# A change to a kernel

A Trainium2 kernel in raw Bass. Each change is traced through the code before it is run; then its result is given, and at the end why.

## The inputs

From the reference program:

~~~python
D_MODEL = 1024
BATCH = 1
SEQ = 256
DEPTH = 2
CTX_LEN = 256
GRID_W = 64
HEAD_DIM = 64
D_CONV = 256
CONV_W = 3
H_NA = 6
WIN_R_MAX = 8
WIN_C = 16
H_Q = 6
H_KV = 2
WINDOW = 128
BLK_Q = 128
ROPE_BASE = 10000.0
D_NA = H_NA * HEAD_DIM
D_SW = H_Q * HEAD_DIM
D_KV = H_KV * HEAD_DIM
D_MIX = D_CONV + D_NA + D_SW
N_BRANCH = 3
IN_COLS = 3 * D_CONV + 3 * D_NA + D_SW + 2 * D_KV + N_BRANCH * D_MODEL
N_GROUPS = 4
EXP_PER_GROUP = 8
N_EXPERTS = N_GROUPS * EXP_PER_GROUP
TOP_K = 2
D_EXPERT = 256
MOE_BLK = 256
EPS = 1e-6
NEG_INF = -1e30
kernel_name = "hybrid_conv_natten_swa_hmoe_dit"
_drawn_inputs = setup_inputs
def setup_inputs(seed: int = 0) -> dict:
    key = jax.random.key(seed)
    ks = jax.random.split(key, 26)
    f32 = jnp.float32
    def nrm(k, shape, scale):
        return jax.random.normal(k, shape, f32) * scale
    w_branch = jnp.concatenate([
        nrm(ks[12], (DEPTH, D_CONV, D_MODEL), D_CONV ** -0.5),
        nrm(ks[13], (DEPTH, D_NA, D_MODEL), D_NA ** -0.5),
        nrm(ks[14], (DEPTH, D_SW, D_MODEL), D_SW ** -0.5)], axis=1)
    return {
        "x": nrm(ks[0], (BATCH, SEQ, D_MODEL), 1.0),
        "c": nrm(ks[1], (BATCH, D_MODEL), 1.0),
        "ctx": nrm(ks[2], (BATCH, CTX_LEN, D_MODEL), 1.0),
        "c_ctx": nrm(ks[3], (D_MODEL,), 1.0),
        "w_mod": nrm(ks[4], (DEPTH, D_MODEL, 6 * D_MODEL), 0.5 * D_MODEL ** -0.5),
        "b_mod": nrm(ks[5], (DEPTH, 6 * D_MODEL), 0.02),
        "g_attn": 1.0 + nrm(ks[6], (DEPTH, D_MODEL), 0.05),
        "g_ffn": 1.0 + nrm(ks[7], (DEPTH, D_MODEL), 0.05),
        "w_in": nrm(ks[8], (DEPTH, D_MODEL, IN_COLS), D_MODEL ** -0.5),
        "conv_w": nrm(ks[9], (DEPTH, CONV_W, D_CONV), CONV_W ** -0.5),
        "rpb": nrm(ks[10], (DEPTH, H_NA, 2 * WIN_R_MAX - 1, 2 * WIN_C - 1), 0.1),
        "sinks": nrm(ks[11], (DEPTH, H_Q), 0.5),
        "w_branch": w_branch,
        "w_o": nrm(ks[15], (DEPTH, D_MODEL, D_MODEL), D_MODEL ** -0.5),
        "w_rg": nrm(ks[16], (DEPTH, D_MODEL, N_GROUPS), D_MODEL ** -0.5),
        "b_rg": nrm(ks[17], (DEPTH, N_GROUPS), 0.01),
        "w_re": nrm(ks[18], (DEPTH, D_MODEL, N_EXPERTS), D_MODEL ** -0.5),
        "b_re": nrm(ks[19], (DEPTH, N_EXPERTS), 0.01),
        "w_e_gate": nrm(ks[20], (DEPTH, N_EXPERTS, D_MODEL, D_EXPERT), D_MODEL ** -0.5),
        "w_e_up": nrm(ks[21], (DEPTH, N_EXPERTS, D_MODEL, D_EXPERT), D_MODEL ** -0.5),
        "w_e_down": nrm(ks[22], (DEPTH, N_EXPERTS, D_EXPERT, D_MODEL), D_EXPERT ** -0.5),
        "g_final": 1.0 + nrm(ks[23], (D_MODEL,), 0.05),
    }
def setup_inputs(seed=0):
    import zlib
    import numpy as np
    out = dict(_drawn_inputs(seed))
    spreads = {}
    factors = {'rpb': 23.741, 'sinks': 40.637, 'b_rg': 28.707, 'b_re': 7.946}
    for name, (base, spread) in spreads.items():
        noise = np.random.default_rng([zlib.crc32(name.encode()), seed]).standard_normal(out[name].shape)
        drawn = base * np.exp(spread * noise) if base else spread * noise
        out[name] = __import__('jax').numpy.asarray(drawn.astype(out[name].dtype))
    for name, factor in factors.items():
        out[name] = (out[name] * factor).astype(out[name].dtype)
    return out
~~~

## The kernel

This version passes the check below. Parts that the changes do not touch are left out, as marked.

~~~python
from contextlib import ExitStack
import numpy as np
import concourse.bass as bass
from concourse import mybir
P = 128
D = 1024
KD = D // P
SEQ, CTX, DEPTH = 256, 256, 2
NTOK = SEQ + CTX
GRID_W, HD, D_CONV, CONV_W = 64, 64, 256, 3
H_NA, WIN_R_MAX, WIN_C = 6, 8, 16
H_Q, H_KV, WINDOW = 6, 2, 128
# ... lines 13 to 22 left out
DE = 256
# ... lines 24 to 26 left out
RPB_R, RPB_C = 2 * WIN_R_MAX - 1, 2 * WIN_C - 1
ROWS = SEQ // GRID_W
SCALE = HD ** -0.5
CW = 256
SLOTS = 6
# ... lines 32 to 37 left out
KU = 1
AHEAD = 4
# ... lines 40 to 83 left out
    c["thr"] = np.tile(np.arange(1, NBK) * CAP, (P, 1))
    return np.concatenate([c[n].astype(np.float32) for n in CONST_COLS], axis=1)
MOD_IN = [[(0, 2), (0, 4), (0, 3)], [(1, 2), (1, 4), (1, 3)]]
MOD_ROUTE = [[(0, 5), (1, 1), (1, 0)], [(1, 5)]]
MODS = [(0, 1), (0, 0)] + MOD_IN[0] + MOD_ROUTE[0] + MOD_IN[1] + MOD_ROUTE[1]
# ... lines 89 to 94 stand in the diff
        if l == 0:
            out += [("mod", 0, 4 * sec + j) for _, sec in MODS[:2] for j in range(4)]
        out += [("in", l, c) for c in IN_ORDER]
        out += [("mod", k, 4 * sec + j) for k, sec in MOD_IN[l] for j in range(4)]
        for n in range(4):
            out += [("gate", l, 3 * n + b) for b in range(3)] + [("branch", l, n)]
        out += [("wo", l, c) for c in range(4)]
        out += [("mod", k, 4 * sec + j) for k, sec in MOD_ROUTE[l] for j in range(4)]
# ... lines 103 to 110 stand in the diff
    if kind == "branch":
        return 3
    return PIECES.get((kind, index), 1)
STREAM = weight_stream()
AT = {key: j for j, key in enumerate(STREAM)}
LOADED = []
for _j, (_k, _l, _i) in enumerate(STREAM):
    LOADED.append((LOADED[_j - SLOTS] if _j >= SLOTS else 0) + 16 * pieces(_k, _i))
# ... lines 119 to 132 left out
SPLIT = []
for _l in range(DEPTH):
# ... lines 135 to 137 left out
    SPLIT += [("wo", _l, c) for c in range(4)]
AFTER = dict(zip(SPLIT, SPLIT[1:]))
BRANCH = [(0, 1), (2, 3, 4), (5, 6, 7)]
BRANCH_OF = [b for b, ks in enumerate(BRANCH) for _ in ks]
BRANCH_END = [ks[-1] for ks in BRANCH]
UNITS = KD // KU
# ... lines 144 to 147 left out
for _key in SPLIT:
    for _q in range(UNITS):
        _n += counted(_key, _q)
        UNIT_COUNT.append(_n)
OUTS = [proj_outputs(l) for l in range(DEPTH)]
# ... lines 153 to 165 left out
def steps(l):
    heads = [("na", h) for h in range(H_NA)] + [("win", g * 3 + h) for h in range(H_Q // H_KV) for g in range(H_KV)]
    return [(family, h, on_ctx) for on_ctx in ((False, True) if l < DEPTH - 1 else (False,)) for family, h in heads]
STEPS = [steps(l) for l in range(DEPTH)]
STEP0 = [0, len(STEPS[0])]
QT = [4, 2]
QN = [q * P for q in QT]
QT0 = [0, 4]
def lat_steps(l, s):
    return sum(not x[2] for k in range(l) for x in STEPS[k]) + sum(not x[2] for x in STEPS[l][:s + 1])
def width(l, s):
    family, _, on_ctx = STEPS[l][s]
    return (CTX if on_ctx else NTOK) + (family == "win")
SMALL = 16 * 6
def lin(i, first, per):
    return first if i is None else i * per + first
def program(nc, t, out):
    ctx = ExitStack()
    with ctx:
        def sb(name, shape, dt=F32):
            return ctx.enter_context(nc.sbuf_tensor(name, shape, dt))
        def rounded(name, shape):
            with nc.sbuf_tensor(name + "_r", shape, F32R) as view:
                pass
            return view, sb(name, shape)
        def sem(name):
            return ctx.enter_context(nc.semaphore(name))
        yd = nc.dram_tensor("expert_rows", (ROWS_D, D), F32, kind="Internal").ap()
        mod_rows = nc.dram_tensor("mod_rows", (DEPTH, 6, 2, D), F32, kind="Internal").ap()
        consts = sb("consts", [P, sum(CONST_COLS.values())])
        at, C = 0, {}
        for name, n in CONST_COLS.items():
            C[name] = consts[:, at:at + n]
            at += n
        ident = C["ident"]
        ring = sb("ring", [P, SLOTS, KD * CW])
# ... lines 202 to 209 stand in the diff
        strip_r, strip = rounded("strip", [P, H_NA, 6 * GRID_W])
        att_r, att = rounded("att", [P, 3 * 2 * 516 + 2048])
        cond = sb("cond", [P, 2, KD])
        cond_s = sb("cond_s", [P, 2, KD])
        cond32 = sb("cond32", [P, KD, 32])
        w_router = sb("w_router", [P, KD, NR])
        g_rows = sb("g_rows", [P, DEPTH, CW])
        f_mul = sb("f_mul", [P, KD, 2])
        f_add = sb("f_add", [P, KD, 2])
        sq = sb("sq", [P, 16])
        b_router = sb("b_router", [P, NR])
        sinks_bc = sb("sinks_bc", [P, H_Q])
        convw = sb("convw", [P, 2, CONV_W])
        stat = sb("stat", [P, 24])
        negmax = sb("negmax", [P, 3, 2])
        esum = sb("esum", [P, 3, 2])
        rsum = sb("rsum", [P, 3, 2])
        top_g = sb("top_g", [P, 4, 8])
        idx_g = sb("idx_g", [P, 4, 8], U32)
        top_e = sb("top_e", [P, 4, 8])
        idx_e = sb("idx_e", [P, 4, 8], U32)
        rt = sb("rt", [P, 64])
        slots_f = sb("slots_f", [P, 2, 4])
        slots_u = sb("slots_u", [P, 2, 4], U32)
        wts = sb("wts", [P, 2, 4])
        meta = sb("meta", [1, 1 + SPILL[0]], I32)
        def tile(n, k=1):
            return arena[:, n:n + k, :].rearrange("p a b -> p (a b)")
# ... lines 238 to 241 left out
        col_mul = sb("col_mul", [P, KD, 2])
        col_add = sb("col_add", [P, KD, 2])
        g_col = sb("g_col", [P, DEPTH, KD])
# ... lines 245 to 252 left out
        sel = [att_r[:, 1320 + 1024 * b:2344 + 1024 * b].rearrange("p (t s) -> p t s", t=4) for b in range(2)]
        sel_one = att[:, 3368:4392].rearrange("p (t s) -> p t s", t=4)
        sel_spill = arena_r[:, 8, 0:4 * CAP].rearrange("p (t s) -> p t s", t=4)
        sel_spill_one = arena[:, 9, 0:4 * CAP].rearrange("p (t s) -> p t s", t=4)
        sel_slot = sb("sel_slot", [P, 2, 4])
# ... lines 258 to 263 stand in the diff
        spill_y = tile(14, 2)[0:CAP, :]
        S = [att[:, 1032 * b:1032 * b + 1032].rearrange("p (t c) -> p t c", t=2) for b in range(3)]
        PT = [att[:, 3096 + 1024 * b:4120 + 1024 * b].rearrange("p (k q) -> p k q", k=4) for b in range(2)]
        hidT = [att[:, 4392 + 2 * P * b:4392 + 2 * P * (b + 1)].rearrange("p (k s) -> p k s", k=2) for b in range(2)]
        rev = strip[:, :, :].rearrange("p a b -> p (a b)")
        sig = [att[:, 512 * b:512 * b + 512] for b in range(6)]
        got = [[att[:, (2 * b + j) * D:(2 * b + j + 1) * D] for j in range(2)] for b in range(2)]
# ... lines 271 to 286 left out
        small_in = [sem(f"small_in{l}") for l in range(DEPTH)]
# ... lines 288 to 291 left out
        row_out = {key: sem(f"row_out{key[0]}_{key[1]}") for key in ((0, 2), (0, 4), (0, 3), (0, 5), (1, 2), (1, 5))}
        gate_a_in = [sem(f"gate_a_in{l}") for l in range(DEPTH)]
        gate_f_in = [sem(f"gate_f_in{l}") for l in range(DEPTH)]
# ... lines 295 to 299 left out
        f_x_dve = sem("f_x_dve")
        f_x_act = sem("f_x_act")
        hT_act = sem("hT_act")
        hT_dve = sem("hT_dve")
        h_rows = sem("h_rows")
# ... lines 305 to 310 stand in the diff
        mod_out = sem("mod_out")
        sq_done = sem("sq_done")
        ms_ready = sem("ms_ready")
        std_ready = sem("std_ready")
        ident_in = sem("ident_in")
# ... lines 316 to 350 left out
        branch_done = sem("branch_done")
# ... lines 352 to 357 left out
        wo_done = sem("wo_done")
# ... lines 359 to 391 left out
        spill_dma = [sem(f"spill_dma{l}") for l in range(DEPTH)]
        spill_out = [sem(f"spill_out{l}") for l in range(DEPTH)]
        spill_step = [sem(f"spill_step{l}") for l in range(DEPTH)]
# ... lines 395 to 405 left out
        def chunk(key):
            return ring[:, AT[key] % SLOTS, :].rearrange("p (k n) -> p k n", n=CW)
        def mod_chunk(key):
            return ring[:, AT[key] % SLOTS, :].rearrange("p (k n) -> p k n", n=D)
        def landed(eng, key, i=None):
            j = AT[key]
            eng.wait_ge(loaded[j % SLOTS], lin(i, LOADED[j], 16 * 3 * UNROLL // SLOTS))
# ... lines 413 to 429 left out
        def unit_read(u):
            kind, l, c = SPLIT[u // UNITS]
            if counted(SPLIT[u // UNITS], u % UNITS):
                return unit_done, UNIT_COUNT[u]
            if kind == "branch":
                return branch_done, 24 * l + 6 * c + 2 * BRANCH_OF[u % UNITS] + 2
            if kind == "in":
                return proj_done, last_out(l, c)
            if kind == "gate":
                return gate_done, 24 * l + 2 * c + 2
            return wo_done, 4 * QT0[l] + QT[l] * (c + 1)
        def split_ahead(split, key, following):
            if key:
                for q in range(AHEAD, UNITS):
                    split(key, q)
            if following:
                for q in range(AHEAD):
# ... lines 447 to 450 left out
        def out_place(l, what, c, arg):
            if what == "val":
                return vals[:, arg, (c - 6) * CW:(c - 5) * CW], CW
            n = NTOK if arg[1] >= T_NK else QN[l]
            return arena[:, arg[1], 0:n], n
        def small_loads(eng, l):
            for dst, src in (
# ... lines 458 to 463 left out
            ):
                eng.dma_start(dst, src).then_inc(small_in[l], 16)
        def load_rev(eng, l, heads=range(H_NA)):
            for r in range(2):
                for h in heads:
                    off = ((l * H_NA + h) * RPB_R + 5 - r) * RPB_C - 48
                    src = bass.AP(t["rpb"].tensor, off, [[1, GRID_W], [RPB_C, 6], [1, GRID_W]])
                    dst = rev[r * GRID_W:(r + 1) * GRID_W, h * 384:(h + 1) * 384]
                    eng.dma_start(dst.rearrange("p (j c) -> p j c", j=6), src).then_inc(rev_in, 16)
# ... lines 473 to 477 left out
        def _(sp):
            def released(key, i=None):
                kind, l, c = key
                if kind == "mod":
                    return mod_done, 4 * MOD_AT[(l, c // 4)] + c % 4 + 1
                if kind in ("in", "gate", "branch", "wo"):
                    return w_lo_ready, UNIT0[key] + UNITS
                done = {"eg": e_gate_done, "eu": e_up_done, "ed": down_done}[kind]
                return done, lin(i, E0[l] + c // 2 + 1, PPI)
            def load(j, i=None, e=None):
                kind, l, c = STREAM[j]
                dst = chunk(STREAM[j])
                if j >= SLOTS:
                    sp.wait_ge(*released(STREAM[j - SLOTS], i))
                done = loaded[j % SLOTS]
                if kind == "mod":
                    sec, j2 = divmod(c, 4)
                    src = t["w_mod"][l].rearrange("(p k) n -> p k n", k=KD)[:, 2 * j2:2 * j2 + 2, sec * D:(sec + 1) * D]
                    sp.dma_start(mod_chunk(STREAM[j]), src).then_inc(done, 16)
                elif kind in ("in", "gate"):
                    src = t["w_in"][l].rearrange("(p k) n -> p k n", k=KD)
                    if kind == "gate":
                        n, b = divmod(c, 3)
                        a = COL_G + b * D + n * CW
                        parts = [(0, a, CW)]
                    elif c <= 5:
                        parts = [(0, c * CW, CW)]
                    elif c == 6:
                        parts = [(0, COL_NV, CW)]
                    elif c == 7:
                        parts = [(0, COL_NV + CW, P), (P, COL_WV, P)]
                    else:
                        heads = [(0, 0), (0, 1), (1, 0), (1, 1)] if c == 8 else [(2, 0), (2, 1)]
                        parts = [(n * HD, COL_WQ + (g * 3 + tt) * HD, HD) for n, (tt, g) in enumerate(heads)]
                        if c == 9:
                            parts.append((P, COL_WK, P))
                    assert len(parts) == pieces(kind, c)
                    for to, fr, n in parts:
                        sp.dma_start(dst[:, :, to:to + n], src[:, :, fr:fr + n]).then_inc(done, 16)
                elif kind == "branch":
                    w = t["w_branch"][l][:, c * CW:(c + 1) * CW]
                    o2 = D_CONV + D_NA
                    sp.dma_start(dst[:, 0:5, :], w[0:o2].rearrange("(k p) n -> p k n", p=P)).then_inc(done, 16)
                    for g in range(2):
                        rows = w[o2 + g * 3 * HD:o2 + (g + 1) * 3 * HD]
                        sp.dma_start(dst[g * HD:(g + 1) * HD, 5:8, :],
                                     rows.rearrange("(t r) n -> r t n", r=HD)).then_inc(done, 16)
                elif kind == "wo":
                    src = t["w_o"][l].rearrange("(k p) n -> p k n", p=P)[:, :, c * CW:(c + 1) * CW]
                    sp.dma_start(dst, src).then_inc(done, 16)
                else:
# ... lines 529 to 534 stand in the diff
            j = 0
            for l in range(DEPTH):
                if l:
                    for tt in range(QT[0]):
                        sp.wait_ge(got_in[tt], 32)
                first = AT[("eg", l, 6)]
# ... lines 541 to 546 stand in the diff
                    for u in range(PPI):
                        for q, first in enumerate((6, 7, 6, 7, 4, 5)):
                            load(j, i, sp.snap(i * UNROLL + (2 * u + first)))
                            j += 1
                j = AT[("eg", l, 2 * TAIL + 2)]
                last = AT[("ed", l, NE - 1)]
# ... lines 553 to 555 left out
                sp.wait_ge(meta_ready, l + 1)
                n_spill = sp.value_load(meta[0:1, 0:1], min_val=0, max_val=SPILL[l])
                with sp.If(n_spill > 0):
                    with sp.Fori(0, SPILL[l]) as b:
                        with sp.If(b < n_spill):
                            e = sp.value_load(meta[0:1, bass.ds(b + 1, 1)], min_val=0, max_val=NE - 1)
                            sp.wait_ge(spill_step[l], b * 12 + 1)
                            for dst, name in ((spill_gu[0], "w_e_gate"), (spill_gu[1], "w_e_up"),
                                              (spill_d, "w_e_down")):
                                w = t[name][l][bass.ds(e, 1)].rearrange("a r n -> (a r) n")
                                sp.dma_start(dst, w.rearrange("(p k) n -> p (k n)", p=P)).then_inc(spill_dma[l], 16)
        @block.gpsimd
        def _(pool):
# ... lines 569 to 573 left out
            def mod_bias():
                pool.memset(modr[:, :, :, :], 0.0).then_inc(bias_zero, 1)
                pool.wait_ge(bias_zero, 1)
                for l in range(DEPTH):
                    for s in range(2):
                        src = t["b_mod"][l].rearrange("(a j n) -> j a n", a=6, j=4)
                        pool.dma_start(modr[s:P:32, l, :, :], src).then_inc(bias_in, 16)
            def ffn_scale_rows():
                pool.memset(g_rows[:, :, :], 0.0).then_inc(g_rows_zero, 1)
                pool.wait_ge(g_rows_zero, 1)
                for l in range(DEPTH):
# ... lines 585 to 595 left out
            def zero_rows():
                zero = att[:, 0:D]
# ... lines 598 to 615 left out
            def merge(l):
# ... lines 617 to 622 left out
                for pair in range(4):
                    for half in range(2):
                        pool.wait_ge(gated, 24 * l + 6 * pair + 2 + half + 1)
                        pool.tensor_tensor(mT[:, 2 * pair + half, 0:n], sig[half][:, 0:n], sig[2 + half][:, 0:n], ALU.add)\
                            .then_inc(m_begun, 1)
                    for half in range(2):
                        pool.wait_ge(m_begun, 8 * l + 2 * pair + half + 1)
                        pool.wait_ge(gated, 24 * l + 6 * pair + 4 + half + 1)
                        m = mT[:, 2 * pair + half, 0:n]
                        pool.tensor_tensor(m, m, sig[4 + half][:, 0:n], ALU.add).then_inc(m_ready, 1)
            def residual(l):
                for c in range(4):
                    for tt in range(QT[l]):
                        r = c * QT[l] + tt
                        pool.wait_ge(upd_ready, 4 * QT0[l] + r + 1)
                        x = X[:, tt, c * CW:(c + 1) * CW]
                        pool.tensor_tensor(x, x, upd[r % 4], ALU.add).then_inc(x_attn, 1)
            def combine(l):
# ... lines 641 to 643 left out
                for tt in range(QT[l]):
# ... lines 645 to 655 left out
            for l in range(DEPTH):
                conv(l)
                rows_out(l, 2)
                if l:
                    pool.wait_ge(y_gated, QT0[1])
# ... lines 661 to 665 left out
                if l == 0:
                    pool.wait_ge(branch_done, 24)
# ... lines 668 to 678 left out
        def _(pe):
            mm, turn = nc.tensor.matmul, nc.tensor.transpose
            def mod(l, sec, j2):
# ... lines 682 to 686 left out
                landed(pe, ("mod", l, 4 * sec + j2))
                w = mod_chunk(("mod", l, 4 * sec + j2))
                for k in (0, 1):
                    for q in range(4):
                        ins = mm(banks[32 * q:32 * q + 32, mod_bank(l, sec), 0:CW], cond32[:, 2 * j2 + k, :],
                                 w[:, k, q * CW:(q + 1) * CW], start=j2 == 0 and k == 0, stop=j2 == 3 and k == 1)
                ins.then_inc(mod_done, 1)
            def turn_h(l):
                pe.wait_ge(f_col_ready, 2 * (l + 1))
                for tt in range(QT[l]):
                    pe.wait_ge(f_x_dve, QT0[l] + tt + 1)
                    pe.wait_ge(f_x_act, QT0[l] + tt + 1)
# ... lines 699 to 729 left out
            def split_units(key, outs, sides, done, rows=None):
                for q in range(UNITS):
                    u = UNIT0[key] + q
                    pe.wait_ge(w_lo_ready, u + 1)
                    if rows is not None:
# ... lines 735 to 750 left out
            def val_sides(buf, kk, k, tt):
                hh, hl = (h[:, k, tt * P:(tt + 1) * P] for h in (h_hi, h_lo))
                return (hh, w_hi[:, buf, kk, :]), (hl, w_hi[:, buf, kk, :]), (hh, w_lo[:, buf, kk, :])
            def project(l):
# ... lines 755 to 761 left out
                for c in IN_ORDER:
                    mine = [(o, arg) for o, (what, ch, arg) in enumerate(OUTS[l]) if what in ("chan", "val") and ch == c]
                    if c in IN_TILES:
                        ns = {half: NTOK if tn >= T_NK else QN[l] for _, (half, tn) in mine}
                        split_units(("in", l, c), [(bank(o)[:, 0:ns[half]], half) for o, (half, _) in mine],
                                    chan_sides(ns), proj_done, (h_lo_ready, KD * l) if c == 0 else None)
                    else:
                        split_units(("in", l, c), [(bank(o)[:, 0:CW], tt) for o, tt in mine], val_sides, proj_done)
# ... lines 770 to 790 left out
            def scores(l, s, part):
# ... lines 792 to 801 left out
                for b in range(2):
                    for e in range(2):
                        family, h, _ = STEPS[l][s + e]
# ... lines 805 to 822 left out
            def attend(l, s):
# ... lines 824 to 829 left out
                for q in range(n):
                    for e in range(2):
                        family, h, _ = STEPS[l][s + e]
# ... lines 833 to 855 left out
            def merge(l):
# ... lines 857 to 859 left out
                def bank(pair, r):
                    q = 12 * pair + r
# ... lines 862 to 868 left out
                for pair in range(4):
                    for b in range(3):
                        split_units(("gate", l, 3 * pair + b), [(bank(pair, 2 * b + half), half) for half in range(2)],
                                    chan_sides({0: n, 1: n}), gate_done)
                    for k in range(KD):
                        u = UNIT0[("branch", l, pair)] + k
                        b = BRANCH_OF[k]
                        if k == BRANCH[b][0]:
                            outs = [bank(pair, 6 + 2 * b + half) for half in range(2)]
# ... lines 878 to 880 left out
                        for half in range(2):
                            wh, wl = (w[:, u % AHEAD, 0, half * P:(half + 1) * P] for w in (w_hi, w_lo))
                            for p_, (wt, y) in enumerate(((wh, yh), (wh, yl), (wl, yh))):
                                ins = mm(outs[half], wt, y, start=k == BRANCH[b][0] and p_ == 0,
                                         stop=k == BRANCH[b][-1] and p_ == 2)
                            if k == BRANCH[b][-1]:
                                ins.then_inc(branch_done, 1)
                        if k != BRANCH[b][-1]:
                            ins.then_inc(unit_done, 1)
            def out_proj(l):
                for c in range(4):
                    outs = []
                    for tt in range(QT[l]):
                        r = c * QT[l] + tt
                        if r >= 8:
                            pe.wait_ge(upd_ready, 4 * QT0[l] + r - 7)
                        outs.append((banks[:, r % 8, 0:CW], tt))
                    split_units(("wo", l, c), outs, val_sides, wo_done, (m_lo_ready, 8 * l) if c == 0 else None)
            def route(l):
# ... lines 900 to 908 left out
                for tt in range(QT[l]):
                    ins = turn(banks[:, 2, tt * NR:(tt + 1) * NR], lgT[:, tt * P:(tt + 1) * P], ident[0:NR, 0:NR])
                ins.then_inc(lg_done, 1)
            def ranks(l):
                pe.wait_ge(pick_ready, l + 1)
                nt = QT[l]
# ... lines 915 to 923 left out
            def pick_x(l, picked, k, out):
                for tt in range(QT[l]):
                    for h in (th_hi, th_lo):
                        ins = mm(out, h[:, tt, k * P:(k + 1) * P], picked[:, tt, :],
                                 start=tt == 0 and h is th_hi, stop=tt == QT[l] - 1 and h is th_lo)
                return ins
            def widen(x, bank, ws):
                for k in range(KD):
                    for e, w in enumerate(ws):
                        ins = mm(banks[e * CAP:(e + 1) * CAP, bank, 0:DE], x[:, k, e * CAP:(e + 1) * CAP],
                                 w[:, k * DE:(k + 1) * DE], start=k == 0, stop=k == KD - 1)
# ... lines 935 to 937 left out
                    ins = turn(banks[:, H_BANK, k * P:k * P + n], hid[b][0:n, k::2], ident[0:n, 0:n])
                return ins
            def down(rows, ws):
                for half in range(2):
# ... lines 942 to 955 stand in the diff
                    pe.wait_ge(sel_ready, lin(i, n + 1, PPI // 2))
                if 4 * n + q >= 2:
                    pe.wait_ge(xeT_ready, lin(i, 4 * n + q - 1, 2 * PPI))
                for kk in range(2):
                    ins = pick_x(l, sel[n % 2], 2 * q + kk, banks[:, X_BANK + q % 2, kk * SEQ:(kk + 1) * SEQ])
                ins.then_inc(xe_turned, 1)
            def first_x(l):
                n = Q0[l]
                nt = QT[l]
                pe.wait_ge(sel_ready, n + 1)
                picked = sel[n % 2]
                for k in range(KD):
# ... lines 968 to 970 left out
                    for tt in range(nt):
                        if k == 0:
                            pe.wait_ge(th_hi_ready, QT0[l] + tt + 1)
                        mm(banks[:, k, 0:SEQ], th_hi[:, tt, k * P:(k + 1) * P], picked[:, tt, :], start=tt == 0, stop=False)
                for tt in range(nt):
                    pe.wait_ge(th_lo_ready, QT0[l] + tt + 1)
# ... lines 977 to 980 left out
            def step_gu(l, p, i=None):
                n = E0[l] + p
                ws = pair("eg", l, p, i)
# ... lines 984 to 988 left out
                widen(x, G_BANK, ws).then_inc(e_gate_done, 1)
                ws = pair("eu", l, p, i)
                if n:
                    pe.wait_ge(hid_ready, lin(i, n, PPI))
                widen(x, U_BANK, ws).then_inc(e_up_done, 1)
            def step_h(l, p, i=None):
                n = E0[l] + p
                if n:
                    pe.wait_ge(hidT_ready, lin(i, n, PPI))
                pe.wait_ge(hid_ready, lin(i, n + 1, PPI))
                hold()
# ... lines 1000 to 1006 stand in the diff
                down(hidT[n % 2], ws).then_inc(down_done, 1)
            def pair_step(l, p, i=None):
                d = p // 2 + 1
                ahead = p % 2 == 0 and d < NQUAD
# ... lines 1011 to 1031 left out
            def spill(l):
# ... lines 1033 to 1035 left out
                with pe.If(n_spill > 0):
                    with pe.Fori(0, SPILL[l]) as b:
                        with pe.If(b < n_spill):
                            step = spill_step[l]
                            pe.wait_ge(step, b * 12 + 3)
# ... lines 1041 to 1043 left out
                            ins.then_inc(step, 1)
                            pe.wait_ge(step, b * 12 + 6)
                            pe.wait_ge(spill_dma[l], b * 48 + 48)
                            widen(xeT[0], G_BANK, [spill_gu[0]])
                            widen(xeT[0], U_BANK, [spill_gu[1]]).then_inc(step, 1)
                            pe.wait_ge(step, b * 12 + 9)
# ... lines 1050 to 1056 stand in the diff
                if l == 0:
                    pe.wait_ge(ident_in, 16)
                    for j2 in range(4):
                        mod(0, 1, j2)
                        if j2 in (1, 2):
# ... lines 1062 to 1081 left out
                pe.wait_ge(upd_ready, 4 * QT0[l] + 3 * QT[l])
                for j2 in range(4):
                    mod(*MOD_ROUTE[l][0], j2)
                pe.wait_ge(upd_ready, 4 * (QT0[l] + QT[l]))
# ... lines 1086 to 1099 left out
        def _(act):
# ... lines 1101 to 1116 left out
            def ffn_squares(l, c):
                for tt in range(QT[l]):
                    act.wait_ge(x_attn, 4 * QT0[l] + c * QT[l] + tt + 1)
                    at = slice(c * CW, (c + 1) * CW)
                    fn(htok[:, tt, at], X[:, tt, at], ACT.Square, accum_out=sq[:, 4 * tt + c:4 * tt + c + 1]).then_inc(f_sq_done, 1)
            def ffn_norm(l):
# ... lines 1123 to 1126 left out
                for tt in range(QT[l]):
                    r = stat[:, 12 + tt:13 + tt]
                    if l:
                        ins = fn(htok[:, tt, :].rearrange("p (k s) -> p k s", k=KD)[:, :, 64:P],
                                 X[:, tt, 512:D].rearrange("p (s k) -> p k s", k=KD), ACT.Copy, scale=r)
                    else:
                        ins = fn(htok[:, tt, 512:D], X[:, tt, 512:D], ACT.Copy, scale=r)
# ... lines 1134 to 1147 left out
            def scale_x(l, tt):
# ... lines 1149 to 1151 left out
                fn(xn[tt][:, 512:D], X[:, tt, 512:D], ACT.Copy, scale=stat[:, 12 + tt:13 + tt]).then_inc(xn_act, 1)
            def begin(l):
# ... lines 1154 to 1162 left out
                for q in range(AHEAD):
# ... lines 1164 to 1166 left out
                for k in range(1, KD):
                    if k >= AHEAD:
# ... lines 1169 to 1173 left out
            def split_w(key, q):
                u = UNIT0[key] + q
                if q == 0:
                    landed(act, key)
                if u >= AHEAD:
                    act.wait_ge(*unit_read(u - AHEAD))
                fn(w_hi[:, u % AHEAD, :, :], chunk(key)[:, q * KU:(q + 1) * KU, :], ACT.Copy).then_inc(w_hi_ready, 1)
# ... lines 1181 to 1227 left out
            def gates(l):
                n = QN[l]
                fn(stat[:, 17:18], ident[:, 0:1], ACT.Sigmoid)
                for pair in range(4):
                    for r in range(6):
                        g = 3 * pair + r // 2
                        if r % 2 == 0:
                            split_ahead(split_w, ("gate", l, g), AFTER[("gate", l, g)])
                        act.wait_ge(gate_done, 24 * l + 6 * pair + r + 1)
                        if pair:
                            act.wait_ge(m_ready, 8 * l + 2 * (pair - 1) + r % 2 + 1)
                        fn(sig[r][:, 0:n], banks[:, (12 * pair + r) % 8, 0:n], ACT.Sigmoid).then_inc(sig_ready, 1)
                    if pair < 3:
                        split_ahead(split_w, ("branch", l, pair), AFTER[("branch", l, pair)])
# ... lines 1242 to 1259 left out
            def route(l):
                nt = QT[l]
                if l:
                    act.wait_ge(wo_done, 4 * (QT0[l] + nt))
                    for tt in range(nt):
                        act.wait_ge(f_x_act, QT0[l] + tt + 1)
                        act.wait_ge(f_x_dve, QT0[l] + tt + 1)
# ... lines 1267 to 1272 left out
                )):
                    act.wait_ge(router_exp_in, 2 * l + r + 1)
                    fn(dst, src, ACT.Exp).then_inc(router_exp, 1)
                if l == 0:
                    act.wait_ge(wo_done, 4 * nt)
# ... lines 1278 to 1281 left out
            def silu(l, p, i=None):
# ... lines 1283 to 1286 left out
                fn(act_g[n % 2], banks[:, G_BANK, 0:DE], ACT.Silu).then_inc(silu_ready, 1)
# ... lines 1288 to 1312 left out
            def spill(l):
# ... lines 1314 to 1317 left out
                step = spill_step[l]
                with act.If(n_spill > 0):
                    act.nop().then_inc(step, 1)
                    act.nop().then_inc(spill_out[l], 16)
                    with act.Fori(0, SPILL[l]) as b:
                        with act.If(b < n_spill):
                            row = act.snap(b * CAP + MAIN)
                            act.wait_ge(step, b * 12 + 7)
                            fn(act_g[0][0:CAP, :], banks[0:CAP, G_BANK, 0:DE], ACT.Silu).then_inc(step, 1)
                            act.wait_ge(spill_out[l], b * 16 + 16)
                            act.wait_ge(step, b * 12 + 12)
                            fn(spill_y, banks[0:CAP, Y_BANK:Y_BANK + 2, :].rearrange("p a b -> p (a b)"), ACT.Copy)\
                                .then_inc(step, 1)
                            act.wait_ge(step, b * 12 + 13)
                            act.dma_start(yd[bass.ds(row, CAP), :], spill_y).then_inc(spill_out[l], 16)
                    act.wait_ge(spill_out[l], n_spill * 16 + 16)
                    act.nop().then_inc(step, 1)
# ... lines 1335 to 1363 left out
            for tt in range(2):
                act.wait_ge(x_moe, QT0[1] + tt + 1)
# ... lines 1366 to 1373 left out
        def _(dve):
# ... lines 1375 to 1384 left out
            def mod_add(l, sec):
                n = MOD_AT[(l, sec)]
                if n == 0:
                    dve.wait_ge(bias_in, 16 * 2 * DEPTH)
# ... lines 1389 to 1391 left out
                if sec == 4:
                    link(ins)
                    dve.wait_ge(g_rows_in, 16 * 2 * DEPTH)
                    ins = v.scalar_tensor_tensor(dst, dst, 1.0, g_rows[:, l, :], ALU.add, ALU.mult)
                ins.then_inc(mod_out, 1)
            def rstd(m, tiles):
                dve.wait_ge(sq_done, 8 + len(tiles))
                v.tensor_scalar(stat[:, 4:8], stat[:, 0:4], 1.0 / D, EPS, ALU.mult, ALU.add).then_inc(ms_ready, 1)
# ... lines 1400 to 1444 left out
            def ffn_norm(l):
# ... lines 1446 to 1449 left out
                dve.wait_ge(f_sq_done, 4 * (QT0[l] + nt))
                link(v.tensor_reduce(stat[:, 0:nt], sq[:, 0:4 * nt].rearrange("p (t c) -> p t c", c=4), AX.X, ALU.add))
                v.tensor_scalar(stat[:, 4:8], stat[:, 0:4], 1.0 / D, EPS, ALU.mult, ALU.add).then_inc(ms_ready, 1)
# ... lines 1453 to 1480 left out
            def rest_rows(l):
                for tt in range(QT[l]):
                    dve.wait_ge(th_hi_ready, QT0[l] + tt + 1)
# ... lines 1484 to 1489 left out
            def split_w(key, q):
                u = UNIT0[key] + q
                dve.wait_ge(w_hi_ready, u + 1)
                v.tensor_tensor(w_lo[:, u % AHEAD, :, :], chunk(key)[:, q * KU:(q + 1) * KU, :],
                                w_hi[:, u % AHEAD, :, :].bitcast(F32), ALU.subtract).then_inc(w_lo_ready, 1)
# ... lines 1495 to 1586 left out
            def gates(l):
# ... lines 1588 to 1592 left out
                for pair in range(4):
# ... lines 1594 to 1602 left out
                    def product(r):
                        dve.wait_ge(branch_done, 24 * l + 6 * pair + r + 1)
                        dve.wait_ge(sig_ready, 24 * l + 6 * pair + r + 1)
                        s = sig[r][:, 0:n]
                        v.tensor_tensor(s, s, banks[:, (12 * pair + 6 + r) % 8, 0:n], ALU.mult).then_inc(gated, 1)
# ... lines 1608 to 1628 left out
            def residual(l):
                dve.wait_ge(gate_a_in[l], 16 * (2 - l))
                for c in range(4):
                    split_ahead(split_w, ("wo", l, c), ("wo", l, c + 1) if c < 3 else None)
                    for tt in range(QT[l]):
                        r = c * QT[l] + tt
                        dve.wait_ge(wo_done, 4 * QT0[l] + r + 1)
                        if r >= 4:
                            dve.wait_ge(x_attn, 4 * QT0[l] + r - 3)
# ... lines 1638 to 1782 left out
            def take_hid(l, p, i=None):
# ... lines 1784 to 1788 left out
                v.tensor_tensor(hid[n % 2], act_g[n % 2], banks[:, U_BANK, 0:DE], ALU.mult).then_inc(hid_ready, 1)
# ... lines 1790 to 1824 left out
            def spill(l):
                n_spill = dve.value_load(meta[0:1, 0:1], min_val=0, max_val=SPILL[l])
                step = spill_step[l]
                slots = sel_slot[:, :, 0:QT[l]]
                link(v.tensor_scalar(slots, slots_f[:, :, 0:QT[l]], -float(MAIN), None, ALU.add))
                with dve.If(n_spill > 0):
                    with dve.Fori(0, SPILL[l]) as b:
                        with dve.If(b < n_spill):
                            dve.wait_ge(step, b * 12 + 1)
                            equal(l, sel_spill_one, CAP).then_inc(step, 1)
                            dve.wait_ge(step, b * 12 + 2)
                            either(l, sel_spill, sel_spill_one, CAP).then_inc(step, 1)
                            dve.wait_ge(step, b * 12 + 4)
                            v.tensor_scalar(slots, slots, -float(CAP), None, ALU.add).then_inc(step, 1)
# ... lines 1839 to 1846 left out
                            ins.then_inc(step, 1)
                            dve.wait_ge(step, b * 12 + 8)
                            v.tensor_tensor(hid[0][0:CAP, :], act_g[0][0:CAP, :], banks[0:CAP, U_BANK, 0:DE], ALU.mult)\
                                .then_inc(step, 1)
                            dve.wait_ge(step, b * 12 + 10)
                            v.tensor_copy(spill_h[:, :, :],
                                          banks[:, H_BANK, 0:2 * P].rearrange("p (k s) -> p k s", k=2)[:, :, 0:CAP])\
                                .then_inc(step, 1)
            def combine(l):
                dve.wait_ge(gate_f_in[l], 16 * (2 - l))
                dve.wait_ge(wts_ready, l + 1)
                for tt in range(QT[l]):
                    y0, y1 = got[tt]
                    dve.wait_ge(y_weighted, QT0[l] + tt + 1)
# ... lines 1861 to 1863 left out
                    dve.wait_ge(y_summed, QT0[l] + tt + 1)
# ... lines 1865 to 1867 left out
                    dve.wait_ge(y_gated, QT0[l] + tt + 1)
# ... lines 1869 to 1925 left out
~~~

## The check

Each version is built for the chip and then run in the instruction-level simulator with its race detector on. The run must end, and the outputs must be finite and agree with the reference within bounds. A version can fail by a data race, a semaphore race, a deadlock, NaN or inf, wrong values, a read of memory that it has not written, or a refusal by the build. The simulator fills memory that was never written with NaN and refuses most reads of bytes that still belong to an earlier tile.

## Change 1, to the kernel above

~~~diff
--- before.py
+++ after.py
@@ -89,6 +89,8 @@
 MOD_AT = {key: n for n, key in enumerate(MODS)}
 IN_ORDER = [0, 1, 2, 3, 4, 5, 8, 9, 6, 7]
 IN_NEXT = dict(zip(IN_ORDER, IN_ORDER[1:]))
+SPARE = [[0, 1], [0, 1]]
+SPARE_UP = [[], [3]]
 def weight_stream():
     out = []
     for l in range(DEPTH):
@@ -103,8 +105,9 @@
         out += [(kind, l, e) for kind in ("eg", "eu") for e in (0, 1)]
         for p in range(NPAIR):
             if p + 1 < NPAIR:
-                out += [(kind, l, 2 * p + e) for kind in ("eg", "eu") for e in (2, 3)]
-            out += [("ed", l, 2 * p), ("ed", l, 2 * p + 1)]
+                out += [(kind, l, 2 * p + e) for kind in ("eg", "eu") for e in (2, 3)
+                        if kind == "eg" or 2 * p + e not in SPARE_UP[l]]
+            out += [("ed", l, e) for e in (2 * p, 2 * p + 1) if e not in SPARE[l]]
     return out
 PIECES = {("in", 7): 2, ("in", 8): 4, ("in", 9): 3}
 def pieces(kind, index):
@@ -202,8 +205,9 @@
         X = sb("X", [P, 4, D])
         h_hi = sb("h_hi", [P, KD, NTOK], F32R)
         h_lo = sb("h_lo", [P, KD, NTOK], F32R)
-        w_hi = sb("w_hi", [P, AHEAD, KU, CW], F32R)
-        w_lo = sb("w_lo", [P, AHEAD, KU, CW], F32R)
+        w_hi_r, w_hi_f = rounded("w_hi", [P, AHEAD * KU * CW])
+        w_lo_r, w_lo_f = rounded("w_lo", [P, AHEAD * KU * CW])
+        w_hi, w_lo = (w[:, :].rearrange("p (a k n) -> p a k n", a=AHEAD, k=KU) for w in (w_hi_r, w_lo_r))
         arena_r, arena = rounded("arena", [P, 20, 512])
         modr = sb("modr", [P, DEPTH, 6, CW])
         gate_t = sb("gate_t", [P, 2, D])
@@ -258,6 +262,8 @@
         act_g = [arena[:, 12 + b, 0:DE] for b in range(2)]
         hid = [arena[:, 12 + b, DE:2 * DE] for b in range(2)]
         y_sb = [tile(16, 2), tile(18, 2)]
+        spare = [[tile(8, 2), tile(10, 2)], [w_hi_f[:, :], w_lo_f[:, :]]]
+        spare_up = strip[:, :, :].rearrange("p a b -> p (a b)")[:, 0:KD * DE]
         spill_h = sb("spill_h", [P, 2, CAP])
         spill_gu = [att[:, KD * DE * b:KD * DE * (b + 1)] for b in range(2)]
         spill_d = arena[:, 16:20, :].rearrange("p a b -> p (a b)")
@@ -305,6 +311,8 @@
         g_in = sem("g_in")
         rev_in = sem("rev_in")
         loaded = [sem(f"loaded{s}") for s in range(SLOTS)]
+        spare_in = [[sem(f"spare_in{l}_{e}") for e in SPARE[l]] for l in range(DEPTH)]
+        spare_up_in = sem("spare_up_in")
         cond_act = sem("cond_act")
         cond_ready = sem("cond_ready")
         mod_done = sem("mod_done")
@@ -529,6 +537,14 @@
                     name = {"eg": "w_e_gate", "eu": "w_e_up", "ed": "w_e_down"}[kind]
                     w = t[name][l, c] if e is None else t[name][l][bass.ds(e, 1)].rearrange("a r n -> (a r) n")
                     sp.dma_start(ring[:, j % SLOTS, :], w.rearrange("(p k) n -> p (k n)", p=P)).then_inc(done, 16)
+            def load_spare(l, e):
+                if e == 1:
+                    sp.wait_ge(wo_done, 4 * (QT0[l] + QT[l]))
+                else:
+                    sp.wait_ge(branch_done, 24 * (l + 1))
+                for k in range(2):
+                    src = t["w_e_down"][l, e].rearrange("(p k) n -> p k n", k=2)[:, k, :]
+                    sp.dma_start(spare[e][k], src).then_inc(spare_in[l][e], 16)
             for tt in range(4):
                 rows = t["x" if tt < 2 else "ctx"][0]
                 sp.dma_start(X[:, tt, :], rows[tt % 2 * P:(tt % 2 + 1) * P, :]).then_inc(x_in[tt], 16)
@@ -541,6 +557,12 @@
                 while j < first:
                     load(j)
                     j += 1
+                    if j == AT[("wo", l, 3)] + 1:
+                        load_spare(l, 0)
+                        for e in SPARE_UP[l]:
+                            sp.dma_start(spare_up, t["w_e_up"][l, e].rearrange("(p k) n -> p (k n)", p=P)).then_inc(spare_up_in, 16)
+                    if j == AT[("wo", l, 3)] + 1 + SLOTS:
+                        load_spare(l, 1)
                     if j == AT[("in", 0, 2)]:
                         sp.dma_start(consts[:, P:], t["consts"][:, P:]).then_inc(consts_in, 16)
                 with sp.Fori(0, LOOPED) as i:
@@ -942,14 +964,20 @@
                     for k in range(2):
                         for e, w in enumerate(ws):
                             ins = mm(banks[e * CAP:(e + 1) * CAP, Y_BANK + half, :], rows[:, k, e * CAP:(e + 1) * CAP],
-                                     w[:, k * D + half * 512:k * D + half * 512 + 512], start=k == 0, stop=k == 1)
+                                     w[k][:, half * 512:half * 512 + 512], start=k == 0, stop=k == 1)
                 return ins
             def slot_of(key):
                 return ring[:, AT[key] % SLOTS, :]
             def pair(kind, l, p, i):
+                ws = []
                 for e in (2 * p, 2 * p + 1):
-                    landed(pe, (kind, l, e), i)
-                return [slot_of((kind, l, e)) for e in (2 * p, 2 * p + 1)]
+                    if kind == "eu" and e in SPARE_UP[l] and i is None:
+                        pe.wait_ge(spare_up_in, 16)
+                        ws.append(spare_up)
+                    else:
+                        landed(pe, (kind, l, e), i)
+                        ws.append(slot_of((kind, l, e)))
+                return ws
             def step_x(l, d, q, i=None):
                 n = Q0[l] + d
                 if q == 0:
@@ -1000,7 +1028,15 @@
                 turn_hid(n % 2, P).then_inc(hid_turned, 1)
             def step_d(l, p, i=None):
                 n = E0[l] + p
-                ws = pair("ed", l, p, i)
+                ws = []
+                for e in (2 * p, 2 * p + 1):
+                    if e in SPARE[l] and i is None:
+                        pe.wait_ge(spare_in[l][e], 32)
+                        ws.append(spare[e])
+                    else:
+                        landed(pe, ("ed", l, e), i)
+                        w = slot_of(("ed", l, e))
+                        ws.append([w[:, 0:D], w[:, D:2 * D]])
                 if n:
                     pe.wait_ge(y_out, lin(i, n, PPI))
                 pe.wait_ge(hidT_ready, lin(i, n + 1, PPI))
@@ -1050,7 +1086,7 @@
                             hold()
                             turn_hid(0, CAP).then_inc(step, 1)
                             pe.wait_ge(step, b * 12 + 11)
-                            down(spill_h, [spill_d]).then_inc(step, 1)
+                            down(spill_h, [[spill_d[:, 0:D], spill_d[:, D:2 * D]]]).then_inc(step, 1)
                     pe.wait_ge(step, n_spill * 12 + 1)
                     hold()
             for l in range(DEPTH):
~~~

### Trace

1. The hunks, in order.
 - `SPARE`, `SPARE_UP`: experts 0 and 1 of "ed" in both layers, and expert 3 of "eu" in layer 1.
 - `weight_stream`: those keys leave the stream, so `STREAM`, `AT` and `LOADED` change.
 - `w_hi`, `w_lo`: now F32R views over `rounded` pairs, with F32 names `w_hi_f`, `w_lo_f`.
 - `spare` (arena tiles 8-11, `w_hi_f`, `w_lo_f`) and `spare_up` (`strip`).
 - Semaphores `spare_in[l][e]` and `spare_up_in`.
 - `load_spare`, and its calls in the load loop.
 - `down` takes `w[k]`; `pair`, `step_d` and the spill call follow.

2. Stream counts. Layer 0 loses 2 entries, layer 1 loses 3. After `wo`, layer 0 has `MOD_ROUTE[0]` = 3 sections × 4 = 12 chunks, then eg0, eg1, eu0, eu1. Pair 0 then adds eg2, eg3, eu2, eu3 and no "ed". Pair 1 adds eg4, eg5, eu4, eu5, ed2, ed3. The loop starts at `first = AT[("eg", l, 6)]`, and its order per u is eg, eg, eu, eu, ed, ed with offsets 6, 7, 6, 7, 4, 5. From p=2 the stream gives eg6, eg7, eu6, eu7, ed4, ed5, which matches. The removed entries all lie before that point.

3. Do slots in the loop stay consistent? Each trip of the loop loads 6 entries per pair with SLOTS = 6, so slots repeat per pair, and the shift is absorbed by `AT`. `LOADED` at j adds `16 * pieces` to the entry six back, so it is computed from the new stream. `lin(i, LOADED[j], ...)` adds 48·UNROLL/6 = 8·UNROLL per trip. UNROLL counts experts; PPI pairs carry 3·UNROLL entries, each slot getting 3·UNROLL/6 loads of 16, which agrees.

4. Does `released` still name the right reader? For j ≥ 6 it waits on the release of `STREAM[j-6]`. "ed" counts `E0[l] + c//2 + 1` on `down_done`, which `step_d` still increments for pair 0. In the loop, with i set, j-6 is the same kind one pair earlier. On the first trip eg6 (j = first) waits for `STREAM[first-6]`, which is eg4: `e_gate_done` ≥ E0+3, and `lin(0, ...)` gives `first`. Before the change the six-back entry of eg6 was eg4 too, so this is unchanged. ed4 replaces ed2, in the same pattern.

5. Is there a deadlock in the straight part? Layer 0: eg4 follows eg2, eg3, eu2, eu3, and its six-back entry is eu0. Its wait is `e_up_done` ≥ E0+1, needing only eg0, eg1, eu0, eu1, all loaded earlier. eu4 six-back is eg2, needing gate of pair 1, loaded. ed2 six-back is eu2, `e_up_done` ≥ E0+2. ed3 follows eu3. Does PE reach gate and up of pair 1 without ed0? step_d(0) uses the spare, loaded by SP before these. Each wait points backwards.

6. Layer 1: the stream is eg0, eg1, eu0, eu1, eg2, eg3, eu2, then eg4, eg5, eu4, eu5, ed2, ed3, then eg6. eg4 is six after eg1, which needs `e_gate_done` for pair 0. eg5 six-back is eu0; eu4: eu1; eu5: eg2; ed2: eg3; ed3: eu2. Now eg6's six-back is eg4, and from there the pattern holds. eu3 is never in `AT` under layer 1. Who indexes it? `pair` avoids it when `i is None`. In the loop the traced pairs are later ones, with keys at offsets the left-out lines choose. `AT` of ed0 or ed1 is never looked up if the base pair's keys exceed 1. The left-out `pair_step` calls cannot be seen. `E0` and `released` use no removed key.

7. `load_spare(l, 0)` is called after wo3 is issued. It waits `branch_done` ≥ 24(l+1) and writes tiles 8-11 of arena, 512 columns each: `tile(8, 2)` = 1024 = D, likewise `tile(10, 2)`. Arena tiles 8-11 in the merge phase: who reads them? The branch matmuls read yh, yl from places in left-out lines. `branch_done` at 24(l+1) is the last branch matmul of the layer. `mT`, `upd`, `xeT`, `th_hi`, `xn` have left-out places. The printed `sel_spill` is `arena_r[:, 8]` and `sel_spill_one` is `arena[:, 9]`; these are written in `spill` after all pairs, so after step_d(0).

8. Does spill's write order after step_d(0)'s read of tiles 8-11? DVE spill waits on `step` ≥ 1 from ACT nop, and DVE has itself waited for results of later pairs, whose PE work follows `down_done`. The order holds.

9. In layer 1, does the layer-1 spare load follow layer 0's spill reads of tiles 8, 9? It waits for `branch_done` 48, long after layer 0. Closed.

10. Spare 1 goes into `w_hi_f` and `w_lo_f`. Size: AHEAD·KU·CW = 4·1·256 = 1024 = D, so each holds one k half. It waits `wo_done` ≥ 4·(QT0+QT): 16 in layer 0, 24 in layer 1. `wo_done` counts one per output of each c, 4·QT per layer, the last in unit order. The last unit's matmuls of wo3 are the final readers of w_hi and w_lo. DVE's `w_lo` subtraction reads `w_hi`, and PE waits `w_lo_ready` before those matmuls, so it is ordered.

11. Does `split_ahead` write ahead into w_hi after wo3? `SPLIT` appends wo 0-3 last for a layer, then layer 1's keys, and `AFTER = dict(zip(SPLIT, SPLIT[1:]))`. So AFTER[("wo", 0, 3)] would be in0 of layer 1. DVE's residual passes `("wo", l, c+1) if c < 3 else None`, so it does not cross the layer. The next split of layer 1 is `begin(l)` with `for q in range(AHEAD)`. Its ACT writes to w_hi for in0 wait `unit_read(u-AHEAD)`, a wo reading. Must they come after step_d(0) of layer 0 reads spare[1]?

12. `begin(1)` on ACT follows layer 0's experts in program order, and ACT's silu, the y evacuation and the wait of `down_done` come between. ACT's last silu of layer 0 waits a gate count at which PE has passed step_d(0) by far. The chunk in0 of layer 1 must also land, and its SP load waits release of expert chunks. So the writes are after the read. DVE's w_lo write waits `w_hi_ready`. Closed.

13. When does call 2 fire? `j == AT[wo3] + 1 + SLOTS`. In layer 0, twelve mod chunks follow wo3, so j is reached. SP waits there for `wo_done` 16, with mods 0-5 loaded. Do the six mods need more than wo? The mod at wo3+6 has waited wo3's `w_lo_ready`. PE runs `mod` of MOD_ROUTE after `upd_ready` 3·QT, that is between wo outputs; chunks 0-3 are loaded. The wo weights are all issued, so `wo_done` 16 is reachable. In layer 1, MOD_ROUTE[1] has one section, four chunks, then eg0, eg1: wo3+6 is eg1, before `first`. PE needs mods 0-3 only. Reachable.

14. Call 1 stalls SP on `branch_done` 24(l+1) just after wo3 is issued. The wo3 load had to wait for release of the entry six back: wo0, wo1, wo2, branch3, gate11, gate10, so gate 10. Branch 3 and gate 11 are loaded already, so PE finishes them. No cycle. ACT's splits of wo0 need only loaded wo chunks.

15. `spare_up` is `strip`, 6·384 = 2304 columns, and KD·DE = 2048 fits. It is loaded in layer 1 after `branch_done` 48. `rev` serves attention, over before the merge's last branch. Layer 1 has no later `load_rev`. Is the strip used for anything else late in layer 1? The declared views show only `rev` and `strip_r`; others are left out.

16. Dtypes: `w_hi` was F32R; the view is created by `rounded`, then `.rearrange` to four dimensions. `w_hi[:, u % AHEAD, :, :].bitcast(F32)` now acts on an AP, and `w_hi[:, buf, kk, :]` slices it. `h_hi` style handles and `att_r` rearranged APs are used likewise. Expert matmuls use F32 weights from `ring`, and `spare` is F32 too. `rounded` exits the view's context and reallocates the same bytes, as with arena.

17. DMA shape: src `[:, k, :]` is [128, 1024] with "(p k) n", k=2, rows 2p+k. The ring layout "p (k n)" gives the same rows at k·D. `hidT` uses `hid[..., k::2]`, matching. `spare_in` gets 2×16 = 32, waited at 32 in full. Semaphores added: 4 + 1 = 5; the total is not fully printed.

18. Tiles 8-11 between wo and step_d(0). `load_spare(0, 0)` may land during the wo phase, so any user of tiles 8-11 from then to step_d(0) would clash. Known neighbours: `act_g`, `hid` at 12-13, `spill_y` 14-15, `y_sb` 16-19. The chosen tiles sit in a gap otherwise held by the spill selectors, and the wait on the last branch suits operands y read in the merge. The other views are left out.

19. The riskiest new accesses are the writes to tiles 8-11 after `branch_done` and to w_hi, w_lo after `wo_done`. The second is closed by `sp.wait_ge(wo_done, 4 * (QT0[l] + QT[l]))`; the first by `sp.wait_ge(branch_done, 24 * (l + 1))`, as far as the printed views show. No fault was found; a pass is forecast, with doubt over the unseen arena views.

Verdict before the run: it passes the check (chance of passing: 77 in 100).

### Result

The version passed the check. It also gave the right result on a Trainium2 chip.

## Why change 1 passed

A near version failed with a data race:

~~~text
RaceCondition: Single-core race (core 0)
WRITE(ring) without proper synchronization with prior op WRITE(ring) that updates loaded5 to 704, but this WRITE only waited on loaded5 >= 688. Both are SDMA packets (numbered per (queue, engine) ring, over the whole run, in the order their producers registered them): prior is packets on HWDGE queue of SP (qSPDynamicHW) engines 0,1,2,3,4,5,6,7,8,9,10,11,12,13,14,15 (#276 on engine 0); current is packets on HWDGE queue of SP (qSPDynamicHW) engines 0,1,2,3,4,5,6,7,8,9,10,11,12,13,14,15 (#282 on engine 0): same ring (engine 0), but no packet from #276 up to (not including) #282 carries DMB or WB, [cut]
[cut]
~~~

From that version to this one (the hunks that bear on the fault; 4 others are left out):

~~~diff
--- before.py
+++ after.py
@@ -90,5 +90,6 @@
 IN_ORDER = [0, 1, 2, 3, 4, 5, 8, 9, 6, 7]
 IN_NEXT = dict(zip(IN_ORDER, IN_ORDER[1:]))
-SPARE = [[0, 1], [0, 1, 2]]
+SPARE = [[0, 1], [0, 1]]
+SPARE_UP = [[], [3]]
 def weight_stream():
     out = []
@@ -105,5 +106,6 @@
         for p in range(NPAIR):
             if p + 1 < NPAIR:
-                out += [(kind, l, 2 * p + e) for kind in ("eg", "eu") for e in (2, 3)]
+                out += [(kind, l, 2 * p + e) for kind in ("eg", "eu") for e in (2, 3)
+                        if kind == "eg" or 2 * p + e not in SPARE_UP[l]]
             out += [("ed", l, e) for e in (2 * p, 2 * p + 1) if e not in SPARE[l]]
     return out
~~~

The place where this could break is the release wait in the loop. `load` waits on `released(STREAM[j - SLOTS], i)`, and `lin` adds PPI for each trip. That extrapolation is valid only if the wait named by the key six places back also covers the last reader of the slot's previous tenant on later trips.

In layer 1, `SPARE_UP = [[], [3]]` removes eu3, while ed2 stays. The six entries before eg6 are therefore eg4, eg5, eu4, eu5, ed2, ed3, the same kinds as eg6, eg7, eu6, eu7, ed4, ed5. On every trip, each load waits for the matrix product that last read its slot.

The near version put expert 2 in `SPARE[1]`, which dropped ed2. Its six entries were eu3, eg4, eg5, eu4, eu5, ed3. The first trip is still sound. From the second, the load in eg6's place waits on `e_up_done` one pair short though its slot held an eg matrix, the one in eu6's place waits on `e_gate_done` though its slot held an eu matrix, and the one in ed4's place waits on `e_up_done` though its slot held an ed matrix. None of these waits covers the last reader of the slot. The message shows this: a ring write reached only `loaded5 >= 688`, while the earlier write takes it to 704, one load of 16 further. The message names no expert, but the slot tells the load: counted from `weight_stream`, eg6 of layer 1 is entry 215 in the near version, and 215 % 6 = 5, so it is the load in eg6's place. The rule comes from the code.

The trace in hindsight. The forecast was right. Steps 4 and 6 decided it: same kind one pair earlier, and eg6 behind eg4 in layer 1. Recounted, the six before eg6 are eg4, eg5, eu4, eu5, ed2, ed3. One clause of step 13 is false: `out_proj` issues all wo outputs in one function with no `mod` call inside, so PE does not run the `mod` products between wo outputs; `upd_ready` at 3·QT only shows how far DVE has come, and the step's conclusion stands. Step 6 asserts "from there the pattern holds" without running a second trip, where the near version breaks; step 19 ranks arena tiles 8-11 and `w_hi`, `w_lo` as riskiest instead. Steps 7, 15 and 18 left the other users of those tiles and of `strip` open, step 6 the `pair_step` calls, and step 12 leaned on unseen ACT lines. The pass settles these for the simulator, and the chip run gave the right result.

To carry over. When entries leave a ring's load stream ahead of a loop whose release waits are extrapolated per trip, list the last SLOTS entries before the loop and check that each has the kind of the loop load it precedes by SLOTS, then test the second trip.
